# S5 state read-out: four tile buffers, two of them in the idle `hn` tensor, and the output matmuls issued once per group of four tiles

A Trainium2 kernel in raw Bass, reviewed for correctness before it was run.

## The reference

~~~python
import math
import jax, jax.numpy as jnp
from jax import lax
import numpy as np
D_MODEL = 1024
BATCH = 1
SEQ = 256
DEPTH = 2
D_MIX = D_MODEL
D_MLSTM = D_MIX // 2
D_S5 = D_MIX - D_MLSTM
MLSTM_HEADS = 4
MLSTM_HEAD_DIM = D_MLSTM // MLSTM_HEADS
MLSTM_CHUNK = 64
CONV_WIDTH = 4
S5_GROUP = 16
S5_GROUPS = D_S5 // S5_GROUP
S5_STATE = 64
D_FF_DENSE = 2816
N_EXPERTS = 8
TOP_K = 2
D_FF_EXPERT = 3584
N_DENSE = (DEPTH + 1) // 2
N_MOE = DEPTH // 2
RMS_EPS = 1e-6
PROJ_SPLITS = (D_MLSTM, 2 * D_MLSTM, 3 * D_MLSTM, 4 * D_MLSTM,
               4 * D_MLSTM + MLSTM_HEADS, 4 * D_MLSTM + 2 * MLSTM_HEADS)
PROJ_COLS = 4 * D_MLSTM + 2 * MLSTM_HEADS + D_S5
kernel_name = "hybrid_mlstm_s5_moe_trunk"
def rmsnorm(x, g):
    xf = x.astype(jnp.float32)
    y = xf * lax.rsqrt(jnp.mean(xf * xf, axis=-1, keepdims=True) + RMS_EPS)
    return (y * g.astype(jnp.float32)).astype(x.dtype)
def causal_dwconv(x, w):
    c = x.shape[-1]
    return lax.conv_general_dilated(
        x, w[:, None, :].astype(x.dtype), window_strides=(1,),
        padding=((w.shape[0] - 1, 0),),
        dimension_numbers=("NWC", "WIO", "NWC"), feature_group_count=c)
def _mlstm_chunk(carry, xs):
    c_state, n_state, m_state = carry
    q, k, v, lf, li = xs
    L = q.shape[2]
    b = jnp.cumsum(lf, axis=-1)
    causal = jnp.tril(jnp.ones((L, L), dtype=bool))
    log_d = jnp.where(causal, b[..., :, None] - b[..., None, :] + li[..., None, :], -jnp.inf)
    m_inter = b + m_state[..., None]
    m_t = jnp.maximum(m_inter, jnp.max(log_d, axis=-1))
    d = jnp.exp(log_d - m_t[..., None])
    inter = jnp.exp(m_inter - m_t)
    s = jnp.einsum('bhtd,bhsd->bhts', q, k) * d
    num = jnp.einsum('bhts,bhse->bhte', s, v) + inter[..., None] * jnp.einsum('bhtd,bhde->bhte', q, c_state)
    den = jnp.sum(s, axis=-1) + inter * jnp.einsum('bhtd,bhd->bht', q, n_state)
    h = num / jnp.maximum(jnp.abs(den), jnp.exp(-m_t))[..., None]
    b_end = b[..., -1]
    log_w = b_end[..., None] - b + li
    m_new = jnp.maximum(b_end + m_state, jnp.max(log_w, axis=-1))
    w = jnp.exp(log_w - m_new[..., None])
    decay = jnp.exp(b_end + m_state - m_new)
    c_new = decay[..., None, None] * c_state + jnp.einsum('bhs,bhsd,bhse->bhde', w, k, v)
    n_new = decay[..., None] * n_state + jnp.einsum('bhs,bhsd->bhd', w, k)
    return (c_new, n_new, m_new), h
def mlstm(q, k, v, li, lf):
    B, S, H, dh = q.shape
    nc = S // MLSTM_CHUNK
    to_chunks = lambda t: t.reshape(B, nc, MLSTM_CHUNK, H, dh).transpose(1, 0, 3, 2, 4)
    g_chunks = lambda t: t.reshape(B, nc, MLSTM_CHUNK, H).transpose(1, 0, 3, 2)
    init = (jnp.zeros((B, H, dh, dh), jnp.float32), jnp.zeros((B, H, dh), jnp.float32),
            jnp.zeros((B, H), jnp.float32))
    _, h = lax.scan(_mlstm_chunk, init,
                    (to_chunks(q), to_chunks(k), to_chunks(v), g_chunks(lf), g_chunks(li)))
    return h.transpose(1, 0, 3, 2, 4).reshape(B, S, H, dh)
def s5_ssm(u, a_re, a_im, log_dt, b_re, b_im, c_re, c_im, d_skip):
    S = u.shape[1]
    dt = jnp.exp(log_dt)[:, None]
    mag = jnp.exp(a_re * dt)
    ab_re = mag * jnp.cos(a_im * dt)
    ab_im = mag * jnp.sin(a_im * dt)
    lam2 = a_re * a_re + a_im * a_im
    z_re = ab_re - 1.0
    f_re = (z_re * a_re + ab_im * a_im) / lam2
    f_im = (ab_im * a_re - z_re * a_im) / lam2
    bb_re = f_re[..., None] * b_re - f_im[..., None] * b_im
    bb_im = f_re[..., None] * b_im + f_im[..., None] * b_re
    bu_re = jnp.einsum('gph,bsgh->bsgp', bb_re, u)
    bu_im = jnp.einsum('gph,bsgh->bsgp', bb_im, u)
    shape_a = (1, S) + ab_re.shape
    a_seq_re = jnp.broadcast_to(ab_re[None, None], shape_a)
    a_seq_im = jnp.broadcast_to(ab_im[None, None], shape_a)
    def combine(e1, e2):
        a1r, a1i, b1r, b1i = e1
        a2r, a2i, b2r, b2i = e2
        return (a2r * a1r - a2i * a1i, a2r * a1i + a2i * a1r,
                a2r * b1r - a2i * b1i + b2r, a2r * b1i + a2i * b1r + b2i)
    _, _, x_re, x_im = lax.associative_scan(combine, (a_seq_re, a_seq_im, bu_re, bu_im), axis=1)
    y = (jnp.einsum('ghp,bsgp->bsgh', c_re, x_re) - jnp.einsum('ghp,bsgp->bsgh', c_im, x_im)
         + d_skip * u)
    return y
def hybrid_mixer(h, w_in, conv_qk, b_igate, b_fgate, norm_mlstm, a_re, a_im, log_dt,
                 b_re, b_im, c_re, c_im, d_skip, w_glu, norm_s5, w_out):
    B, S, _ = h.shape
    f32 = jnp.float32
    proj = h @ w_in
    q_pre, k_pre, v, o_pre, i_pre, f_pre, u = jnp.split(proj, PROJ_SPLITS, axis=-1)
    qk = jax.nn.silu(causal_dwconv(jnp.concatenate([q_pre, k_pre], axis=-1), conv_qk)).astype(f32)
    hd = (B, S, MLSTM_HEADS, MLSTM_HEAD_DIM)
    q = qk[..., :D_MLSTM].reshape(hd)
    k = qk[..., D_MLSTM:].reshape(hd) * (MLSTM_HEAD_DIM ** -0.5)
    vv = v.astype(f32).reshape(hd)
    li = i_pre.astype(f32) + b_igate.astype(f32)
    lf = jax.nn.log_sigmoid(f_pre.astype(f32) + b_fgate.astype(f32))
    hm = mlstm(q, k, vv, li, lf)
    hm = hm * lax.rsqrt(jnp.mean(hm * hm, axis=-1, keepdims=True) + RMS_EPS)
    hm = hm.reshape(B, S, D_MLSTM) * norm_mlstm.astype(f32)
    hm = jax.nn.sigmoid(o_pre.astype(f32)) * hm
    ug = u.astype(f32).reshape(B, S, S5_GROUPS, S5_GROUP)
    ys = s5_ssm(ug, a_re.astype(f32), a_im.astype(f32), log_dt.astype(f32),
                b_re.astype(f32), b_im.astype(f32), c_re.astype(f32), c_im.astype(f32),
                d_skip.astype(f32).reshape(S5_GROUPS, S5_GROUP)).reshape(B, S, D_S5)
    g = jax.nn.gelu(ys)
    ys = g * jax.nn.sigmoid(g @ w_glu.astype(f32))
    ys = ys * lax.rsqrt(jnp.mean(ys * ys, axis=-1, keepdims=True) + RMS_EPS) * norm_s5.astype(f32)
    mixed = jnp.concatenate([hm, ys], axis=-1).astype(h.dtype)
    return mixed @ w_out
def swiglu(x, w_gate, w_up, w_down):
    return (jax.nn.silu(x @ w_gate) * (x @ w_up)) @ w_down
def moe_swiglu(x, w_router, b_router, w_gate, w_up, w_down):
    B, S, D = x.shape
    xt = x.reshape(B * S, D)
    logits = (xt @ w_router).astype(jnp.float32) + b_router.astype(jnp.float32)
    top_v, top_i = lax.top_k(logits, TOP_K)
    gates = jax.nn.softmax(top_v, axis=-1)
    combine = jnp.einsum('tk,tke->te', gates, jax.nn.one_hot(top_i, N_EXPERTS, dtype=jnp.float32))
    out = jnp.zeros_like(xt)
    for e in range(N_EXPERTS):
        out = out + combine[:, e:e + 1].astype(xt.dtype) * swiglu(xt, w_gate[e], w_up[e], w_down[e])
    return out.reshape(B, S, D)
def setup_inputs(seed: int = 0) -> dict:
    key = jax.random.key(seed)
    ks = jax.random.split(key, 32)
    f32 = jnp.float32
    nrm = lambda k, shape, scale: jax.random.normal(k, shape, f32) * scale
    n_idx = jnp.arange(S5_STATE, dtype=f32)
    return {
        "x": nrm(ks[0], (BATCH, SEQ, D_MODEL), 1.0),
        "norm_mix": 1.0 + nrm(ks[1], (DEPTH, D_MODEL), 0.02),
        "w_in": nrm(ks[2], (DEPTH, D_MODEL, PROJ_COLS), D_MODEL ** -0.5),
        "conv_qk": nrm(ks[3], (DEPTH, CONV_WIDTH, 2 * D_MLSTM), CONV_WIDTH ** -0.5),
        "b_igate": nrm(ks[4], (DEPTH, MLSTM_HEADS), 0.1),
        "b_fgate": jnp.linspace(3.0, 6.0, MLSTM_HEADS, dtype=f32)[None, :] + nrm(ks[5], (DEPTH, MLSTM_HEADS), 0.1),
        "norm_mlstm": 1.0 + nrm(ks[6], (DEPTH, D_MLSTM), 0.02),
        "s5_a_re": -0.5 + nrm(ks[7], (DEPTH, S5_GROUPS, S5_STATE), 1e-3),
        "s5_a_im": jnp.pi * n_idx + nrm(ks[8], (DEPTH, S5_GROUPS, S5_STATE), 1e-3),
        "s5_log_dt": jax.random.uniform(ks[9], (DEPTH, S5_GROUPS), f32, math.log(1e-3), math.log(1e-1)),
        "s5_b_re": nrm(ks[10], (DEPTH, S5_GROUPS, S5_STATE, S5_GROUP), (2 * S5_GROUP) ** -0.5),
        "s5_b_im": nrm(ks[11], (DEPTH, S5_GROUPS, S5_STATE, S5_GROUP), (2 * S5_GROUP) ** -0.5),
        "s5_c_re": nrm(ks[12], (DEPTH, S5_GROUPS, S5_GROUP, S5_STATE), (2 * S5_STATE) ** -0.5),
        "s5_c_im": nrm(ks[13], (DEPTH, S5_GROUPS, S5_GROUP, S5_STATE), (2 * S5_STATE) ** -0.5),
        "s5_d": nrm(ks[14], (DEPTH, D_S5), 1.0),
        "w_glu": nrm(ks[15], (DEPTH, D_S5, D_S5), D_S5 ** -0.5),
        "norm_s5": 1.0 + nrm(ks[16], (DEPTH, D_S5), 0.02),
        "w_out": nrm(ks[17], (DEPTH, D_MIX, D_MODEL), D_MIX ** -0.5),
        "norm_ffn": 1.0 + nrm(ks[18], (DEPTH, D_MODEL), 0.02),
        "ffn_w_gate": nrm(ks[19], (N_DENSE, D_MODEL, D_FF_DENSE), D_MODEL ** -0.5),
        "ffn_w_up": nrm(ks[20], (N_DENSE, D_MODEL, D_FF_DENSE), D_MODEL ** -0.5),
        "ffn_w_down": nrm(ks[21], (N_DENSE, D_FF_DENSE, D_MODEL), D_FF_DENSE ** -0.5),
        "moe_w_router": nrm(ks[22], (N_MOE, D_MODEL, N_EXPERTS), D_MODEL ** -0.5),
        "moe_b_router": nrm(ks[23], (N_MOE, N_EXPERTS), 0.01),
        "moe_w_gate": nrm(ks[24], (N_MOE, N_EXPERTS, D_MODEL, D_FF_EXPERT), D_MODEL ** -0.5),
        "moe_w_up": nrm(ks[25], (N_MOE, N_EXPERTS, D_MODEL, D_FF_EXPERT), D_MODEL ** -0.5),
        "moe_w_down": nrm(ks[26], (N_MOE, N_EXPERTS, D_FF_EXPERT, D_MODEL), D_FF_EXPERT ** -0.5),
        "norm_final": 1.0 + nrm(ks[27], (D_MODEL,), 0.02),
    }
def reference(x, norm_mix, w_in, conv_qk, b_igate, b_fgate, norm_mlstm, s5_a_re, s5_a_im,
              s5_log_dt, s5_b_re, s5_b_im, s5_c_re, s5_c_im, s5_d, w_glu, norm_s5, w_out,
              norm_ffn, ffn_w_gate, ffn_w_up, ffn_w_down, moe_w_router, moe_b_router,
              moe_w_gate, moe_w_up, moe_w_down, norm_final):
    for l in range(DEPTH):
        hn = rmsnorm(x, norm_mix[l])
        x = x + hybrid_mixer(hn, w_in[l], conv_qk[l], b_igate[l], b_fgate[l], norm_mlstm[l],
                             s5_a_re[l], s5_a_im[l], s5_log_dt[l], s5_b_re[l], s5_b_im[l],
                             s5_c_re[l], s5_c_im[l], s5_d[l], w_glu[l], norm_s5[l], w_out[l])
        hn = rmsnorm(x, norm_ffn[l])
        j = l // 2
        if l % 2 == 0:
            x = x + swiglu(hn, ffn_w_gate[j], ffn_w_up[j], ffn_w_down[j])
        else:
            x = x + moe_swiglu(hn, moe_w_router[j], moe_b_router[j], moe_w_gate[j],
                               moe_w_up[j], moe_w_down[j])
    return rmsnorm(x, norm_final)
_drawn_inputs = setup_inputs
def setup_inputs(seed=0):
    import zlib
    import numpy as np
    out = dict(_drawn_inputs(seed))
    spreads = {}
    factors = {'b_igate': 64.0,
     'norm_mlstm': 11.494,
     's5_a_re': 64.0,
     'norm_s5': 2.74,
     'moe_b_router': 18.227,
     'norm_final': 9.656,
     's5_b_re': 3.091,
     's5_b_im': 2.904,
     's5_c_re': 2.935,
     's5_c_im': 2.73,
     'norm_ffn': 4.871}
    for name, (base, spread) in spreads.items():
        noise = np.random.default_rng([zlib.crc32(name.encode()), seed]).standard_normal(out[name].shape)
        drawn = base * np.exp(spread * noise) if base else spread * noise
        out[name] = __import__('jax').numpy.asarray(drawn.astype(out[name].dtype))
    for name, factor in factors.items():
        out[name] = (out[name] * factor).astype(out[name].dtype)
    return out
~~~

## The kernel before

This version passed the check below.

Parts that the change does not touch are left out, as marked.

~~~python
from contextlib import ExitStack
import math
import numpy as np
import concourse.bass as bass
from concourse import mybir
F32 = mybir.dt.float32
F32R = mybir.dt.float32r
I32 = mybir.dt.int32
ALU = mybir.AluOpType
ACT = mybir.ActivationFunctionType
AX = mybir.AxisListType.X
P = 128
SEQ, DM = 256, 1024
NT = SEQ // P
KT = DM // P
DEPTH = 2
DH = 128
NH = 4
DML = NH * DH
DS5 = DM - DML
CW = 4
GP = 16
NS = 64
NG = DS5 // GP
CT = DS5 // P
PAIRS = NG // 2
PPC = PAIRS // CT
FD = 2816
FT = FD // P
NE = 8
FE = 3584
GW = 512
NJ = FE // GW
EPS = 1e-6
IF0 = 4 * DML
U0 = IF0 + 2 * NH
F_ROW = 32
QK = 2 * DML // P
CHUNK = 8 * 512
RING = 5
HALF = CHUNK // 2
MRING = 7
PART = HALF // 2
FIRST = 7
SPLIT = 7
PER_ITEM = 6 * NJ
SPLITS = 2 * PER_ITEM
def item_halves():
    order = []
    for j in range(NJ):
        kinds = [("g", j), ("u", j)] + ([("d", j - 1)] if j else [])
        order += [(k, i, h) for k, i in kinds for h in range(2)]
    return order + [("d", NJ - 1, h) for h in range(2)]
SCATTER = (0, 1, 6, 7)
def part_no(kind, j, z=0):
    return 2 * item_halves().index((kind, j, z // 2)) + z % 2
def ffn_parts():
    order = []
    for f in range(FT):
        order += [("fg", f), ("fu", f)] + ([("fd", f - 1)] if f else [])
    return order + [("fd", FT - 1)]
def after_part(n):
    return n + 1 + SPLIT
TWO_PI = 2.0 * math.pi
PI_A = 6.28125
PI_B = float(np.float32(np.round((TWO_PI - PI_A) * 2.0**21) / 2.0**21))
PI_C = TWO_PI - PI_A - PI_B
ROUND_INT = 1.5 * 2.0**23
ROUND_12 = 1.5 * 2.0**11
SIN_SCALE = 6.283185
ROOTS = 2 * NT + 2
NEG = -1.0e30
PICK = 3.0e38
GELU_A = 0.044715
GELU_B = math.sqrt(2.0 / math.pi)
VEC_ROWS = [("norm_mix", KT), ("conv", CW * QK), ("norm_mlstm", NH), ("s5_d", CT), ("norm_s5", CT), ("norm_ffn", KT)]
VEC_PER = sum(n for _, n in VEC_ROWS)
def vec_col(l, name, i=0):
    at = l * VEC_PER
    for n, rows in VEC_ROWS:
        if n == name:
            return at + i
        at += rows
    raise KeyError(name)
def mixer_steps(l):
    proj = {0: [("if", l)], 2: [("qk", l, 0)], 4: [("qk", l, 1)], 6: [("qk", l, 2)], 8: [("qk", l, 3)],
            10: [("v", l, 0)], 11: [("tr", l)], 12: [("v", l, 1)], 14: [("o", l, 0)], 15: [("o", l, 1)]}
    return proj
def mixer_tail(l):
    order = [("mu", l, 0), ("mu", l, 1), ("sc", l, 0), ("sc", l, 1), ("z", l, 0), ("z", l, 1), ("num", l, 0),
             ("mu", l, 2), ("sc", l, 2), ("num", l, 1), ("mu", l, 3), ("sc", l, 3), ("num", l, 2), ("os", l, 0, 0),
             ("ss", l), ("num", l, 3), ("os", l, 0, 1), ("os", l, 1, 0), ("os", l, 1, 1)]
    return order + [("hmT", l, i) for i in range(2)] + [("oh", l, t, c) for t in range(NT) for c in range(2)]
def products():
    out = [(("vec",), "V", 0), (("s5p",), "V", 1)]
# ... lines 96 to 110 left out
    for l in range(DEPTH):
# ... lines 112 to 119 left out
        for i in range(PAIRS):
# ... lines 121 to 123 left out
            if i + 4 < PAIRS:
                lo(("bu", l, i + 4), "V")
            if i % PPC == PPC - 1:
                out.append((("y", l, i // PPC), "Y", 6 + y % 2))
                y += 1
        for n in mixer_tail(l):
# ... lines 130 to 140 left out
        else:
            out.append((("logits",), "A", 5))
            out.append((("router",), "V", 4))
            out.append((("pos",), "V", 5))
    return out
class Banks:
    def __init__(self):
# ... lines 148 to 157 left out
def chunk_plan():
    plan = []
    for l in range(DEPTH):
        plan += [("u", l), ("q", l), ("k", l), ("v", l), ("o", l), ("glu", l), ("out", l, 0), ("out", l, 1)]
        if l == 0:
            for j in range((FD + GW - 1) // GW):
                plan += [("fg", j), ("fu", j), ("fd", j)]
    return plan
def trunk_kernel(nc, x, norm_mix, w_in, conv_qk, b_igate, b_fgate, norm_mlstm, s5_a_re, s5_a_im, s5_log_dt,
                 s5_b_re, s5_b_im, s5_c_re, s5_c_im, s5_d, w_glu, norm_s5, w_out, norm_ffn, ffn_w_gate,
# ... lines 168 to 173 left out
    with ctx:
        def sb(name, shape, dt=F32):
            return ctx.enter_context(nc.sbuf_tensor(name, shape, dt))
        def sem(name):
            return ctx.enter_context(nc.semaphore(name))
# ... lines 179 to 181 left out
        x_res = sb("x_res", [P, NT, DM])
        hn = sb("hn", [P, NT, DM])
        hnT = sb("hnT", [P, KT, SEQ])
        hnT_end = nc.sbuf_base
# ... lines 186 to 195 left out
        s5p = sb("s5p", [P, 3, DEPTH, PAIRS])
        bT = sb("bT", [P, 2, CT, P])
        cT = sb("cT", [P, 3, CT, P])
        fac = sb("fac", [P, 24, PAIRS])
        w_if = sb("w_if", [P, KT, F_ROW + NH])
        w_rt = sb("w_rt", [P, KT, NE])
        b_rt = sb("b_rt", [P, NE])
        b_if = sb("b_if", [NH, DEPTH, 2])
        small = sb("small", [P, 64])
        at = [0]
        def carve(shape, base=None):
            n = int(np.prod(shape))
            a = at[0] if base is None else base
            if base is None:
                at[0] += n
            assert a + n <= 20000, (a, n)
            v = arena[:, a:a + n]
            letters = "abcd"[:len(shape)]
            if len(shape) > 1:
                v = v.rearrange(f"p ({' '.join(letters)}) -> p {' '.join(letters)}",
                                **{k: s for k, s in zip(letters[1:], shape[1:])})
            return v
        qk_pre = carve([QK, SEQ + CW - 1])
        turn = carve([3, 2, SEQ])
        phase = carve([2, 2, SEQ])
        shared = at[0]
        qk = carve([QK, SEQ])
        v_aug = carve([NT, NH, DH + 1])
        o_gate = carve([NT, DML])
        uT = carve([CT, SEQ])
        gT = carve([CT, SEQ])
        ysT = carve([CT, SEQ])
        hm = carve([NT, NH, DH])
        trig = carve([2, 2, 3, SEQ])
        rot = carve([2, 2, SEQ])
        drive = carve([2, SEQ])
        state = carve([2, SEQ])
        back = carve([2, 2, 2, SEQ])
        mix_end = at[0]
        mixT = hn[:, :, :].rearrange("p t d -> p (t d)").rearrange("p (k t) -> p k t", t=SEQ)
        sbase = mix_end - 2 * 2 * 2 * SEQ
        dec = carve([2, SEQ + P], sbase)
        scr = carve([2, SEQ + P], sbase + 2 * (SEQ + P))
        gates = hm[0:NH, :, :, :].rearrange("p a b c -> p (a b c)") \
            .rearrange("p (r t) -> p r t", r=4)
        pbase = mix_end - 8 * SEQ - 2 * SEQ - 2 * SEQ - 4 * SEQ
        b_raw = sb("b_raw", [P, 2, PAIRS, GP])
        c_raw = sb("c_raw", [P, 2, CT, NS])
        b_blk = carve([2, PAIRS, 2, GP], pbase)
        b_tmp = carve([4, PAIRS, GP], pbase + 4 * PAIRS * GP)
        c_dup = carve([2, CT, 2, NS], pbase + 8 * PAIRS * GP)
        vec_rows = carve([P], 0)
        s5_rows = carve([P], P)
        dt_rows = carve([2], 2 * P)
        assert pbase + 8 * PAIRS * GP + 4 * CT * NS <= mix_end
        ring_flat = ring[:, :, :].rearrange("p s n -> p (s n)")
        m_ring = [ring_flat[:, s * HALF:(s + 1) * HALF] for s in range(MRING)]
        split_bytes = 4 * SPLIT * PART
        w_hi = nc.alloc_sbuf_tensor_at("w_hi", [P, SPLIT, PART], F32R, offset=arena_end - 2 * split_bytes)
        w_lo = nc.alloc_sbuf_tensor_at("w_lo", [P, SPLIT, PART], F32R, offset=arena_end - split_bytes)
        assert KT * SEQ <= QK * (SEQ + CW - 1) and 4 * (20000 - shared - 3 * SEQ) >= 2 * split_bytes
        spare = arena[:, 0:DM]
        hnT_hi = nc.alloc_sbuf_tensor_at("hnT_hi", [P, KT, SEQ], F32R, offset=arena_end - 4 * 20000)
        hnT_lo = nc.alloc_sbuf_tensor_at("hnT_lo", [P, KT, SEQ], F32R, offset=hnT_end - 4 * KT * SEQ)
        hn_at = hnT_end - 4 * KT * SEQ - 4 * NT * DM
        f_hid_hi = nc.alloc_sbuf_tensor_at("f_hid_hi", [P, 3, SEQ], F32R, offset=hn_at)
        f_hid_lo = nc.alloc_sbuf_tensor_at("f_hid_lo", [P, 3, SEQ], F32R, offset=hn_at + 4 * 3 * SEQ)
        f_silu = carve([2, SEQ], shared)
        f_hid = carve([SEQ], shared + 2 * SEQ)
        hidT_at = arena_end - 2 * split_bytes - 8 * GW
        hidT_hi = nc.alloc_sbuf_tensor_at("hidT_hi", [P, GW // P, P], F32R, offset=hidT_at)
        hidT_lo = nc.alloc_sbuf_tensor_at("hidT_lo", [P, GW // P, P], F32R, offset=hidT_at + 4 * GW)
        xe_hi = nc.alloc_sbuf_tensor_at("xe_hi", [P, KT, P], F32R, offset=hnT_end - 8 * KT * P)
        xe_lo = nc.alloc_sbuf_tensor_at("xe_lo", [P, KT, P], F32R, offset=hnT_end - 4 * KT * P)
        def behind(shape, a):
            n = int(np.prod(shape))
            v = ring_flat[:, MRING * HALF + a:MRING * HALF + a + n]
            return v if len(shape) == 1 else v.rearrange("p (a b) -> p a b", a=shape[0])
        e_silu = behind([2, GW], 0)
        e_hid = behind([3, GW], 1024)
# ... lines 276 to 289 left out
        ps = [ctx.enter_context(nc.psum_tensor(f"ps{i}", [P, 512], F32)) for i in range(8)]
# ... lines 291 to 323 left out
        tile_done = sem("tile_done")
        back_used = sem("back_used")
        conv_ready = sem("conv_ready")
        qk_ready = sem("qk_ready")
# ... lines 328 to 363 left out
        def bank(name):
            return ps[banks.at[name][3]]
        def arrived(eng, name):
            if name[0] == "y":
                eng.wait_ge(back_used, PAIRS * name[1] + PPC * (name[2] + 1))
            else:
                eng.wait_ge(product_ready, banks.at[name][0])
        def wait_drained(eng, name):
            _, who, n, _ = banks.at[name]
            eng.wait_ge(drained[who], n)
        def open_bank(eng, name):
            if banks.before[name]:
                wait_drained(eng, banks.before[name])
        def chunk(name):
            return ring[:, chunk_no[name] % RING, :]
        def chunk_wait(eng, name):
            n = chunk_no[name]
            eng.wait_ge(ring_full[n % RING], 16 * (n // RING + 1))
        def wait_unused(eng, c):
            kind, i = c[0], c[1]
            if kind in ("fg", "fu", "fd"):
                f = min((i + 1) * GW // P, FT) - 1
                eng.wait_ge(ffn_lo, f_parts.index((kind, f)) + 1)
                return
            last = {"u": ("u", i, 1), "q": ("qk", i, 1), "k": ("qk", i, 3), "v": ("v", i, 1), "o": ("o", i, 1),
                    "glu": ("z", i, 1), "out": ("oh", i, NT - 1, c[-1])}[kind]
            arrived(eng, last)
        f_parts = ffn_parts()
        def ffn_raw(n):
# ... lines 393 to 395 left out
            if kind == "fd":
                return chunk((kind, j))[:, i * DM:(i + 1) * DM]
            return v3(chunk((kind, j))[:, 0:KT * width], KT)[:, :, i * P:(i + 1) * P]
        def ffn_split(n, w):
            part = w[:, n % SPLIT, :]
            return part if f_parts[n][0] == "fd" else v3(part, KT)
        halves = item_halves()
        place = {c: m for m, c in enumerate(halves)}
# ... lines 404 to 406 left out
        def raw_part(q):
            return m_ring[q // 2 % MRING][:, q % 2 * PART:(q % 2 + 1) * PART]
        def part_used(eng, it, kind, j, z=3):
            eng.wait_ge(split_used, it * SPLITS + (part_no(kind, j, z) + 1))
        def v3(ap, k):
            return ap.rearrange("p (k n) -> p k n", k=k)
        block = ctx.enter_context(nc.Block())
        @block.sync
        def _(sp):
# ... lines 416 to 454 left out
            for n, c in enumerate(plan):
                if n == 0:
                    continue
                if n >= RING:
                    wait_unused(sp, plan[n - RING])
# ... lines 460 to 510 left out
            for t in range(NT):
                sp.wait_ge(fin_ready, t + 1)
                sp.dma_start(out[0, t * P:(t + 1) * P, :], hn[:, t, :]).then_inc(s_out, 16)
            sp.wait_ge(s_out, 16 * NT)
        @block.gpsimd
# ... lines 516 to 576 left out
        def _(act):
# ... lines 578 to 638 left out
            def mixer(l):
# ... lines 640 to 653 left out
                for i in range(PAIRS):
# ... lines 655 to 683 left out
                    if i % PPC == 1 and i > PPC:
                        gelu_square(l, i // PPC - 1)
                    if i % PPC == 3 and i > PPC:
                        gelu_tanh(l, i // PPC - 1)
                    if i % 2 == 1 and i // 2 + 2 < PAIRS // 2:
                        trig_pair(l, i // 2 + 2)
# ... lines 690 to 726 left out
            for l in range(DEPTH):
# ... lines 728 to 739 left out
                if l == 0:
                    for j in range(4):
                        wait_drained(act, ("xT", 0, 1, j))
                        k = slice(2 * j, 2 * j + 2)
                        nc.scalar.activation(hnT_hi[:, k, :], hnT[:, k, :], ACT.Copy).then_inc(ffn_x_hi, 1)
                    for n in range(SPLIT, len(f_parts) + SPLIT):
# ... lines 746 to 799 left out
        def _(dve):
            V = nc.vector
# ... lines 802 to 811 left out
            def norm_scale(before, meanwhile=None):
                for t in range(NT):
                    if t == NT - 1 and meanwhile:
                        meanwhile()
                    dve.wait_ge(rs_ready, before + t + 1)
                    V.tensor_scalar(hn[:, t, :], x_res[:, t, :], small[:, t:t + 1], None,
                                    ALU.mult).then_inc(hn_ready, 1)
            def xT(l, what):
# ... lines 820 to 826 left out
            def prep_factors(l):
                a_re, a_im = s5p[:, 0, l, :], s5p[:, 1, l, :]
                F = lambda i: fac[:, i, :]
# ... lines 830 to 861 left out
            def prep_blocks(l):
                F = lambda i: fac[:, i, :]
# ... lines 864 to 868 left out
                V.tensor_tensor(b_tmp[:, 1], b_raw[:, 1], f_im, ALU.mult)
                V.tensor_tensor(b_tmp[:, 2], b_raw[:, 1], f_re, ALU.mult)
                link(V.tensor_tensor(b_tmp[:, 3], b_raw[:, 0], f_im, ALU.mult))
                for g in range(2):
                    r = slice(NS * g, NS * g + NS)
                    V.tensor_tensor(b_blk[r, 0, :, g, :], b_tmp[r, 0], b_tmp[r, 1], ALU.subtract)
                    ins = V.tensor_tensor(b_blk[r, 1, :, g, :], b_tmp[r, 2], b_tmp[r, 3], ALU.add)
                ins.then_inc(blk_ready, 1)
                for g in range(2):
                    ins = V.tensor_copy(c_dup[:, :, :, g, :].rearrange("p a b c -> p (a b) c"),
                                        c_raw[:, :, :, :].rearrange("p a b c -> p (a b) c"))
                ins.then_inc(blk_ready, 1)
                link(V.memset(cT[:, :, :, :], 0.0))
            def prep_c(l):
                for i, n in enumerate(("c_re", "c_im")):
                    arrived(dve, (n, l))
                    src = bank((n, l))[:, :].rearrange("p (k g c) -> p k g c", g=2, c=GP)
                    for g in range(2):
                        r = slice(NS * g, NS * g + NS)
                        for m, sign in ((0, 1.0), (1, -1.0)) if i == 0 else ((2, -1.0),):
                            dst = cT[r, m, :, :].rearrange("p a b -> p (a b)") \
                                .rearrange("p (k g c) -> p k g c", g=2, c=GP)[:, :, g, :]
                            ins = V.tensor_scalar(dst, src[r, :, g, :], sign, None, ALU.mult)
                    ins.then_inc(drained["V"], 1)
            def s5_tile(l, i):
                n = l * PAIRS + i
                b, k = (i // 2) % 2, i % 2
                dve.wait_ge(trig_ready, n // 2 + 1)
                arrived(dve, ("bu", l, i))
                bu = v3(bank(("bu", l, i))[:, :], 2)
                V.tensor_tensor(rot[:, 0, :, :], bu, trig[:, b, k, 0:2, :], ALU.mult)
                ins = V.tensor_tensor(rot[:, 1, :, :], bu, trig[:, b, k, 1:3, :], ALU.mult)
                ins.then_inc(drained["V"], 1)
                wait_drained(dve, ("bu", l, i))
                V.tensor_tensor(drive[:, 0, :], rot[:, 0, 0, :], rot[:, 0, 1, :], ALU.add)
                link(V.tensor_tensor(drive[:, 1, :], rot[:, 1, 1, :], rot[:, 1, 0, :], ALU.subtract))
                decay = fac[:, 19, i:i + 1].to_broadcast([P, SEQ])
                V.tensor_tensor_scan(state[:, 0, :], decay, drive[:, 0, :], 0.0, ALU.mult, ALU.add)
                link(V.tensor_tensor_scan(state[:, 1, :], decay, drive[:, 1, :], 0.0, ALU.mult, ALU.add))
                if n >= 2:
                    dve.wait_ge(back_used, n - 1)
                V.tensor_tensor(back[:, n % 2, 0, :, :], state[:, :, :], trig[:, b, k, 0:2, :], ALU.mult)
                V.tensor_tensor(back[:, n % 2, 1, :, :], state[:, :, :], trig[:, b, k, 1:3, :],
                                ALU.mult).then_inc(tile_done, 1)
            def y_tile(l, c):
                arrived(dve, ("y", l, c))
                col = vec_col(l, "s5_d", c)
                V.scalar_tensor_tensor(out=ysT[:, c, :], in0=uT[:, c, :], scalar=vec[:, col:col + 1],
                                       in1=bank(("y", l, c))[:, 0:SEQ], op0=ALU.mult,
                                       op1=ALU.add).then_inc(drained["Y"], 1)
            def gelu_inner(l, c):
                dve.wait_ge(y_in, CT * l + c + 1)
                link(V.tensor_scalar(gT[:, c, :], gT[:, c, :], GELU_A, 1.0, ALU.mult, ALU.add))
                V.tensor_tensor(gT[:, c, :], gT[:, c, :], ysT[:, c, :], ALU.mult).then_inc(y_tanh, 1)
            def gelu_outer(l, c):
                dve.wait_ge(y_ready, CT * l + c + 1)
                V.scalar_tensor_tensor(out=gT[:, c, :], in0=gT[:, c, :], scalar=1.0, in1=ysT[:, c, :],
                                       op0=ALU.add, op1=ALU.mult).then_inc(glu_ready, 1)
            def conv(l, m):
                wait_drained(dve, ("qk", l, m))
                for w in range(CW):
                    for k in (2 * m, 2 * m + 1):
                        col = vec_col(l, "conv", w * QK + k)
                        src = qk_pre[:, k, w:w + SEQ]
                        if w == 0:
                            ins = V.tensor_scalar(qk[:, k, :], src, vec[:, col:col + 1], None, ALU.mult)
                        else:
                            ins = V.scalar_tensor_tensor(out=qk[:, k, :], in0=src, scalar=vec[:, col:col + 1],
                                                         in1=qk[:, k, :], op0=ALU.mult, op1=ALU.add)
                    if w < CW - 1:
                        link(ins)
                ins.then_inc(conv_ready, 1)
            def gate_start(l):
                G = lambda i: gates[:, i, :]
                arrived(dve, ("if", l))
                rows = bank(("if", l))
                V.tensor_copy(G(3), rows[0:NH, 0:SEQ])
                V.tensor_copy(G(0), rows[F_ROW:F_ROW + NH, 0:SEQ]).then_inc(drained["V"], 1)
                wait_drained(dve, ("if", l))
                link(V.tensor_scalar(G(0), G(0), b_if[:, l, 1:2], None, ALU.add))
                V.scalar_tensor_tensor(out=G(1), in0=G(0), scalar=-1.0, in1=G(0), op0=ALU.mult,
                                       op1=ALU.min).then_inc(g_in, 1)
            def gate_sums(l):
                G = lambda i: gates[:, i, :]
# ... lines 953 to 980 left out
            def head_out(l, h):
# ... lines 982 to 995 left out
                for t in range(NT):
                    ins = V.tensor_tensor_reduce(out=rot[:, 0, 0, t * P:(t + 1) * P], in0=hm[:, t, h, :],
                                                 in1=hm[:, t, h, :], scale=1.0, scalar=0.0, op0=ALU.mult,
                                                 op1=ALU.add, accum_out=small[:, 16 + t * NH + h:17 + t * NH + h])
                return ins
            def mixer_pads():
                V.memset(qk_pre[:, :, 0:CW - 1], 0.0)
# ... lines 1003 to 1030 left out
            for t in range(NT):
                norm_sum(t, hn[:, t, :])
            norm_scale(0)
            dve.wait_ge(s_par, 16 * (2 * len(VEC_ROWS) + 5))
# ... lines 1035 to 1044 left out
            for l in range(DEPTH):
# ... lines 1046 to 1050 left out
                for i in range(PAIRS):
                    s5_tile(l, i)
                    c = i // PPC - 1
                    if c >= 0 and i % PPC == 1:
                        y_tile(l, c)
                    if c >= 0 and i % PPC == 2:
                        gelu_inner(l, c)
                    if c >= 0 and i % PPC == 3:
                        gelu_outer(l, c)
                    if i == 3:
# ... lines 1061 to 1156 left out
            R = lambda i: rt[:, i, :, :]
# ... lines 1158 to 1192 left out
            O = lambda i: over[:, i, :]
# ... lines 1194 to 1225 left out
            def take_tokens(it):
                for half, b in ((0, 5), (1, 2)):
                    dve.wait_ge(e_gather, it * 2 + (half + 1))
                    k = slice(4 * half, 4 * half + 4)
                    w = vec[:, gcol + 4 * half:gcol + 4 * half + 4].unsqueeze(2).to_broadcast([P, 4, P])
                    V.tensor_tensor(xe[:, k, :], v3(ps[b][:, :], 4), w, ALU.mult).then_inc(xe_steps, 1)
# ... lines 1232 to 1254 left out
            def item(it, first=False):
                for q in range(SPLITS):
# ... lines 1257 to 1272 left out
                    if q >= FIRST or not first:
                        low(it, q)
            choose(slice(0, 1))
            item(0, first=True)
            with dve.Fori(1, NE) as e:
# ... lines 1278 to 1283 left out
            for t in range(NT):
                add_out_tile(n_over + NE, t)
                dve.wait_ge(v_add, (n_over + NE) * 4 + (2 * t - 2))
                norm_sum(t, hn[:, t, :])
            dve.wait_ge(s_gfin, 16)
            for t in range(NT):
                dve.wait_ge(rs_ready, ROOTS * DEPTH + t + 1)
                V.scalar_tensor_tensor(out=hn[:, t, :], in0=x_res[:, t, :], scalar=small[:, t:t + 1], in1=gfin,
                                       op0=ALU.mult, op1=ALU.mult).then_inc(fin_ready, 1)
        @block.tensor
        def _(pe):
            M = nc.tensor.matmul
            def done(ins):
                ins.then_inc(product_ready, 1)
            def prep(l):
                pe.wait_ge(blk_ready, 2 * l + 1)
                for i, n in enumerate(("b_re", "b_im")):
                    open_bank(pe, (n, l))
                    for c in range(CT):
                        ins = nc.tensor.transpose(bank((n, l))[:, c * P:(c + 1) * P],
                                                  b_blk[:, i, PPC * c:PPC * c + PPC, :, :]
                                                  .rearrange("p a b c -> p (a b c)"), ident[:, :])
                    done(ins)
                pe.wait_ge(blk_ready, 2 * l + 2)
                for i, n in enumerate(("c_re", "c_im")):
                    open_bank(pe, (n, l))
                    for c in range(CT):
                        ins = nc.tensor.transpose(bank((n, l))[:, c * P:(c + 1) * P],
                                                  c_dup[:, i, c, :, :].rearrange("p a b -> p (a b)"), ident[:, :])
                    done(ins)
            def norm(l, what):
                pe.wait_ge(hn_ready, (2 * l + what + 1) * NT)
                for j in range(4):
                    n = ("xT", l, what, j)
                    open_bank(pe, n)
                    for k in range(2):
                        for t in range(NT):
                            a = (2 * j + k) * P
                            ins = nc.tensor.transpose(bank(n)[:, k * SEQ + t * P:k * SEQ + (t + 1) * P],
                                                      hn[:, t, a:a + P], ident[:, :])
                    done(ins)
            def have_hnT(l, what):
                for j in range(4):
                    wait_drained(pe, ("xT", l, what, j))
            def channels(name, w, cols, last_of=None):
                open_bank(pe, name)
                for i, a in enumerate(cols):
                    for k in range(KT):
                        ins = M(bank(name)[:, i * SEQ:(i + 1) * SEQ], w[:, k, a:a + P], hnT[:, k, :],
                                start=(k == 0), stop=(k == KT - 1))
                return ins
            def mixer(l):
                have_hnT(l, 0)
# ... lines 1337 to 1342 left out
                def bu(i):
                    n = ("bu", l, i)
                    open_bank(pe, n)
                    c, j = divmod(i, PPC)
                    r = slice(32 * j, 32 * j + 32)
                    for m in range(2):
                        ins = M(bank(n)[:, m * SEQ:(m + 1) * SEQ], bT[r, m, c, :], uT[r, c, :], start=True, stop=True)
                    done(ins)
                wait_drained(pe, ("u", l, 1))
                wait_drained(pe, ("b_im", l))
                for i in range(4):
                    bu(i)
                for i in range(PAIRS):
                    for n in mixer_steps(l).get(i, []):
                        if n[0] == "if":
                            pe.wait_ge(s_wif, 32 * (l + 1))
                            open_bank(pe, n)
                            for k in range(KT):
                                ins = M(bank(n)[0:F_ROW + NH, 0:SEQ], w_if[:, k, :], hnT[:, k, :],
                                        start=(k == 0), stop=(k == KT - 1))
                            done(ins)
                        elif n[0] == "tr":
                            pe.wait_ge(gate_rows, l + 1)
                            open_bank(pe, n)
                            for m, src in enumerate((3, 0)):
                                for t in range(NT):
                                    a = (2 * m + t) * NH
                                    ins = nc.tensor.transpose(bank(n)[:, a:a + NH],
                                                              gates[:, src, t * P:(t + 1) * P], ident[0:NH, 0:NH])
                            done(ins)
                        elif n[0] == "qk":
                            c = ("q" if n[2] < 2 else "k", l)
                            chunk_wait(pe, c)
                            a = (n[2] % 2) * 2 * P
                            done(channels(n, v3(chunk(c), KT), (a, a + P)))
                        else:
                            chunk_wait(pe, (n[0], l))
                            open_bank(pe, n)
                            for k in range(KT):
                                ins = M(bank(n)[:, :], hnT[:, k, n[2] * P:(n[2] + 1) * P],
                                        v3(chunk((n[0], l)), KT)[:, k, :], start=(k == 0), stop=(k == KT - 1))
                            done(ins)
                    if i + 4 < PAIRS:
                        bu(i + 4)
                    n = l * PAIRS + i
                    c, j = divmod(i, PPC)
                    if j == 0:
                        open_bank(pe, ("y", l, c))
                    if i == 0:
                        wait_drained(pe, ("c_im", l))
                    pe.wait_ge(tile_done, n + 1)
                    r = slice(32 * j, 32 * j + 32)
                    for q, (m, a, b) in enumerate(((0, 0, 0), (1, 0, 1), (2, 1, 0), (2, 1, 1))):
                        ins = M(bank(("y", l, c))[r, 0:SEQ], cT[:, m, c, 32 * j:32 * j + 32], back[:, n % 2, a, b, :],
                                start=(q == 0), stop=(q == 3))
                    ins.then_inc(back_used, 1)
                for n in mixer_tail(l):
                    kind = n[0]
                    if kind == "mu":
                        open_bank(pe, n)
                        done(M(bank(n)[:, 0:SEQ], head_pick[:, n[2], :], gate_max[:, :], start=True, stop=True))
                    elif kind == "sc":
                        h = n[2]
                        if h == 0:
                            pe.wait_ge(qk_ready, 4 * (l + 1))
                        open_bank(pe, n)
                        M(bank(n)[:, 0:SEQ], qk[:, NH + h, 0:P], qk[:, h, :], start=True, stop=True)
                        done(M(bank(n)[:, SEQ:SEQ + P], qk[:, NH + h, P:SEQ], qk[:, h, P:SEQ], start=True, stop=True))
                    elif kind == "num":
                        h = n[2]
                        open_bank(pe, n)
                        wait_drained(pe, ("sc", l, h))
                        num = v3(bank(n)[:, :], 2)
                        s = scr[:, h % 2, :]
                        M(num[:, 0, 0:DH + 1], s[:, 0:P], v_aug[:, 0, h, :], start=True, stop=True)
                        M(num[:, 1, 0:DH + 1], s[:, P:SEQ], v_aug[:, 0, h, :], start=True, stop=False)
                        done(M(num[:, 1, 0:DH + 1], s[:, SEQ:], v_aug[:, 1, h, :], start=False, stop=True))
                    elif kind == "z":
                        if n[2] == 0:
                            chunk_wait(pe, ("glu", l))
                            pe.wait_ge(glu_ready, CT * (l + 1))
                        w = v3(chunk(("glu", l))[:, 0:DS5 * CT], CT)
                        open_bank(pe, n)
                        for m in range(2):
                            a = (2 * n[2] + m) * P
                            for k in range(CT):
                                ins = M(bank(n)[:, m * SEQ:(m + 1) * SEQ], w[:, k, a:a + P], gT[:, k, :],
                                        start=(k == 0), stop=(k == CT - 1))
                        done(ins)
                    elif kind == "ss":
                        pe.wait_ge(squares_s5, l + 1)
                        open_bank(pe, n)
                        for t in range(NT):
                            for c in range(CT):
                                ins = M(bank(n)[:, t:t + 1], gT[:, c, t * P:(t + 1) * P], ones[:, 0:1],
                                        start=(c == 0), stop=(c == CT - 1))
                        done(ins)
                    elif kind == "hmT":
                        if n[2] == 0:
                            pe.wait_ge(hm_ready, l + 1)
                        open_bank(pe, n)
                        for k in range(2):
                            for t in range(NT):
# ... lines 1446 to 1448 left out
                    else:
# ... lines 1450 to 1456 left out
                        chunk_wait(pe, ("out", l, c))
                        open_bank(pe, n)
                        for k in range(4):
                            ins = M(bank(n)[:, :], mixT[:, k0 + k, t * P:(t + 1) * P],
# ... lines 1461 to 1468 left out
            for l in range(DEPTH):
# ... lines 1470 to 1476 left out
                if l == 0:
                    def down(f):
# ... lines 1479 to 1482 left out
                        for t in range(NT):
                            h_hi = f_hid_hi[:, f % 3, t * P:(t + 1) * P]
                            h_lo = f_hid_lo[:, f % 3, t * P:(t + 1) * P]
                            for c in range(2):
                                if f == 0:
                                    open_bank(pe, ("ffn", t, c))
                                y = bank(("ffn", t, c))[:, :]
                                cols = slice(512 * c, 512 * c + 512)
                                M(y, h_hi, hi[:, cols], start=(f == 0), stop=False)
                                M(y, h_lo, hi[:, cols], start=False, stop=False)
# ... lines 1493 to 1497 left out
                    for f in range(FT):
                        open_bank(pe, ("gu", f))
                        for m, c in enumerate(("fg", "fu")):
                            n = f_parts.index((c, f))
# ... lines 1502 to 1516 left out
            pe.wait_ge(s_rt_in, 32)
            open_bank(pe, ("logits",))
            for k in range(KT):
                ins = M(bank(("logits",))[0:NE, 0:SEQ], w_rt[:, k, :], hnT[:, k, :], start=(k == 0),
                        stop=(k == KT - 1))
            done(ins)
            open_bank(pe, ("router",))
            wait_drained(pe, ("logits",))
            for t in range(NT):
# ... lines 1526 to 1528 left out
            pe.wait_ge(route_mask, 1)
            open_bank(pe, ("pos",))
            b = bank(("pos",))
            M(b[:, 0:NE], lower[:, :], rt[:, 6, 0, :], start=True, stop=True)
# ... lines 1533 to 1536 left out
            def gather(it):
                pe.wait_ge(v_pick, it + 1)
                for half, b in ((0, 5), (1, 2)):
                    for k in range(4):
                        a = (4 * half + k) * P
                        for t in range(NT):
                            ins = M(ps[b][:, k * P:(k + 1) * P], hn[:, t, a:a + P], pick[:, t, :],
                                    start=(t == 0), stop=(t == NT - 1))
                    ins.then_inc(e_gather, 1)
# ... lines 1546 to 1564 left out
            def down(it, j):
                pe.wait_ge(v_hT, it * NJ + (j + 1))
                for z in range(4):
                    q = part_no("d", j, z)
                    pe.wait_ge(lo_ready, it * SPLITS + (q + 1))
                    for n in range(2):
                        y = ps[6 + n][:, :]
                        cols = slice(512 * n, 512 * n + 512)
                        M(y, hidT_hi[:, z, :], w_hi[:, q % SPLIT, cols], start=(j == 0 and z == 0), stop=False)
                        M(y, hidT_lo[:, z, :], w_hi[:, q % SPLIT, cols], start=False, stop=False)
# ... lines 1575 to 1618 left out
_INS = ['x', 'norm_mix', 'w_in', 'conv_qk', 'b_igate', 'b_fgate', 'norm_mlstm', 's5_a_re', 's5_a_im', 's5_log_dt',
# ... lines 1620 to 1622 left out
_OUTS = [((1, SEQ, DM), 'float32')]
def kernel(**inputs):
# ... lines 1625 to 1630 left out
    for name in _INS:
        a = _np.ascontiguousarray(inputs[name])
        arrays[f"in_{name}_dram"] = a
        args.append(nc.dram_tensor(f"in_{name}_dram", a.shape, _mybir.dt.from_np(a.dtype), kind="ExternalInput").ap())
    for i, (shape, dtype) in enumerate(_OUTS):
        dt = _mybir.dt.from_np(_np.dtype(dtype))
        args.append(nc.dram_tensor(f"out_{i}_dram", shape, dt, kind="ExternalOutput").ap())
# ... lines 1638 to 1642 left out
~~~

## The change

The change deepens the buffer between the Vector engine's S5 tiles and TensorE from two slots to four, taking the two extra slots from `hn`, which is idle once its transposes have been taken. TensorE then handles the four tiles of one output bank together. It walks the four accumulation steps outermost and the four 32-column output strips innermost, so consecutive matmuls fall on different column tiles of the array. The Vector engine may run further ahead, and TensorE waits once per group instead of once per tile.

~~~diff
--- before.py
+++ after.py
@@ -231,8 +231,11 @@
         drive = carve([2, SEQ])
         state = carve([2, SEQ])
         back = carve([2, 2, 2, SEQ])
         mix_end = at[0]
+        back_hn = hn[:, :, :].rearrange("p t d -> p (t d)").rearrange("p (s a b t) -> p s a b t", s=2, a=2, b=2)
+        def back_slot(n):
+            return back[:, n % 4] if n % 4 < 2 else back_hn[:, n % 4 - 2]
         mixT = hn[:, :, :].rearrange("p t d -> p (t d)").rearrange("p (k t) -> p k t", t=SEQ)
         sbase = mix_end - 2 * 2 * 2 * SEQ
         dec = carve([2, SEQ + P], sbase)
         scr = carve([2, SEQ + P], sbase + 2 * (SEQ + P))
@@ -904,12 +907,13 @@
                 link(V.tensor_tensor(drive[:, 1, :], rot[:, 1, 1, :], rot[:, 1, 0, :], ALU.subtract))
                 decay = fac[:, 19, i:i + 1].to_broadcast([P, SEQ])
                 V.tensor_tensor_scan(state[:, 0, :], decay, drive[:, 0, :], 0.0, ALU.mult, ALU.add)
                 link(V.tensor_tensor_scan(state[:, 1, :], decay, drive[:, 1, :], 0.0, ALU.mult, ALU.add))
-                if n >= 2:
-                    dve.wait_ge(back_used, n - 1)
-                V.tensor_tensor(back[:, n % 2, 0, :, :], state[:, :, :], trig[:, b, k, 0:2, :], ALU.mult)
-                V.tensor_tensor(back[:, n % 2, 1, :, :], state[:, :, :], trig[:, b, k, 1:3, :],
+                if n >= 4:
+                    dve.wait_ge(back_used, n - 3)
+                slot = back_slot(n)
+                V.tensor_tensor(slot[:, 0, :, :], state[:, :, :], trig[:, b, k, 0:2, :], ALU.mult)
+                V.tensor_tensor(slot[:, 1, :, :], state[:, :, :], trig[:, b, k, 1:3, :],
                                 ALU.mult).then_inc(tile_done, 1)
             def y_tile(l, c):
                 arrived(dve, ("y", l, c))
                 col = vec_col(l, "s5_d", c)
@@ -1385,18 +1389,21 @@
                     if i + 4 < PAIRS:
                         bu(i + 4)
                     n = l * PAIRS + i
                     c, j = divmod(i, PPC)
-                    if j == 0:
-                        open_bank(pe, ("y", l, c))
-                    if i == 0:
+                    if j < PPC - 1:
+                        continue
+                    open_bank(pe, ("y", l, c))
+                    if c == 0:
                         wait_drained(pe, ("c_im", l))
                     pe.wait_ge(tile_done, n + 1)
-                    r = slice(32 * j, 32 * j + 32)
                     for q, (m, a, b) in enumerate(((0, 0, 0), (1, 0, 1), (2, 1, 0), (2, 1, 1))):
-                        ins = M(bank(("y", l, c))[r, 0:SEQ], cT[:, m, c, 32 * j:32 * j + 32], back[:, n % 2, a, b, :],
-                                start=(q == 0), stop=(q == 3))
-                    ins.then_inc(back_used, 1)
+                        for g in range(PPC):
+                            r = slice(32 * g, 32 * g + 32)
+                            ins = M(bank(("y", l, c))[r, 0:SEQ], cT[:, m, c, 32 * g:32 * g + 32],
+                                    back_slot(n - j + g)[:, a, b, :], start=(q == 0), stop=(q == 3))
+                            if q == 3:
+                                ins.then_inc(back_used, 1)
                 for n in mixer_tail(l):
                     kind = n[0]
                     if kind == "mu":
                         open_bank(pe, n)
~~~

## The check

The check is the build for the chip, then a run in the instruction-level simulator with its race detector on. The run must end, and the outputs must be finite and agree with the reference within bounds. The ways it can end:

A. it passes
B. a data race: two accesses to the same memory (SBUF, PSUM or DRAM) that nothing orders, a PSUM bank conflict among them
C. a semaphore race: a wait that different increments can meet, or an increment or clear that is not ordered with a wait and can change what the wait sees
D. deadlock or hang: instructions wait on each other for ever, whether the build finds the cycle, the simulator stops, or the run times out
E. NaN or inf turns up in an output or on the way
F. wrong values: finite, but they differ from the reference by more than the check allows
G. a read of memory that was never written or still holds another tile's data, or an access out of bounds
H. the build refuses the kernel: no space, an operand or instruction that the hardware rules do not allow, or a check of the builder such as low-precision accumulation
I. the chip stops the program with an error

## The review, before the run

**Slot reuse.** Tile n writes `back_slot(n)`, whose last reader is strip g = n%4 of the previous group. `back_used` rises once per strip at q == 3, so that strip's increment brings it to n-4+1 = n-3. This is exactly `dve.wait_ge(back_used, n - 3)`. Strip g's earlier reads (q = 0..2) come first in TensorE order. At the layer change, n = 16 waits for 13 and layer 0 left 16.

**Data into TensorE.** `tile_done >= n + 1` at j = 3 covers all four tiles. `n - j` is 16l+4c, a multiple of four, so `back_slot(n - j + g)` names slot g. Both halves of a slot are written before the increment, so no unwritten bytes are read.

**Counts for `y`.** Four increments per group keep `PAIRS * l + PPC * (c + 1)` correct. They are the last four matmuls, so `y_tile` sees a finished bank.

**`hn` as storage.**
- Shape: 2·1024 = 2·2·2·256.
- Earlier readers are the `xT` transposes. Tile 2 writes `hn` only after `arrived(dve, ("bu", l, i))`, a later TensorE product.
- `f_hid_hi` and `f_hid_lo` also lie in `hn`, but layer 1's norm rewrites that area first.
- Later writers go through `mixT`. The `hmT` half and the gated S5 half follow products (`hmT`, `z`) issued after group 3, and `z` also needs `glu_ready`. Group 3's reads are therefore finished.
- The remaining exposure is an unshown scratch use of `hn` inside the loop. The visible scratch goes to `rot` and the arena.

**Aliases of the old slots.** `c_dup` covers slot 0, and `dec`/`scr` cover slots 0 and 1. Tile 16l still uses slot 0, and the tail still begins after all `y` matmuls.

**PSUM.** Four accumulation groups are now open in one bank: start for g = 0..3, then the accumulating passes. Each writes its own 32 partitions `r`. The Trainium skill's page "PSUM — Partial Sum Buffer" says a starting matmul clears bits only in the quadrants it writes, so g = 1 does not disturb g = 0. It also allows different column tiles into one bank. Each strip keeps its addition order. Opening the bank at j = 3 instead of j = 0 only delays the wait.

**Deadlock.** TensorE's products and `bu` calls wait for no more tiles than before: step i used to need `tile_done` i and now needs 4·(i//4). The one tighter edge is tile 4k, which now needs TensorE step 4k-1 instead of 4k-2.
- Steps 3 and 7 add only `bu(7)` and `bu(11)`. If the low products rotate over four banks, their previous holders are `bu(3)` and `bu(7)`. These are drained in tiles 3 and 7, before the blocked write.
- Step 11 adds `tr` and `bu(15)`, whose previous bank holders would be `bu(11)` and `qk` 3. Neither needs tile 12.
- `tr` also waits for `gate_rows`. The Vector engine must now finish the gate work by iteration 11, where iteration 12 was still possible before. The gate input is product 0, and `tr` sits at step 11 apparently to leave slack, but the calling lines are not shown.
- `y_tile(0)` at tile 5 needs group 0, which needs tiles 0..3. The activation chain behind it needs nothing later.

**Build.** Partial indexing such as `back[:, n % 4]` has a precedent in `b_tmp[:, 1]`. The `continue` skips only the `y` part, because `mixer_tail` lies outside that loop. Operand shapes and output partitions are as before. All Vector operands start at partition 0.

**Least trusted places:** the `gate_rows` wait ahead of group 2, then the interleaved starts in one bank, then unshown uses of `hn`.

Chances: A 0.80, B 0.05, C 0.01, D 0.06, E 0.01, F 0.04, G 0.01, H 0.02, I 0.00.

Forecast: A.

## The result

The version passed the check. It also gave the right result on a Trainium2 chip.

## Which parts matter

Each of these was run through the same check:

- the change without its part at lines 908 to 911 (from `if n >= 2:`) of the kernel before: deadlocked ("DeadlockException: Deadlock detected! / simulate(): machine quiescent with 25 timeline(s) still parked — deadlock: /   core 0 I-10717: parked on DeviceAcquire { device: Engine { engine: Activation, component: WAIT_STAGE }, role: OTHER, parts: DeviceParts { mask: 65535, mode: 0 } }")
- the change without its part at lines 1389 to 1398 (from `if j == 0:`) of the kernel before: failed with a data race ("RaceCondition: Single-core race (core 0) / WRITE(arena) without proper synchronization with prior op READ(arena) which is PE instruction #113, but this WRITE is only synchronized with PE instructions through #88. / Prior Instruction I-5879 :  PE Matmult wait:S[tile_done]>=3 out=[dt.float32@ps6_set+32768:[[512, 32], [1, 256]]] in=[dt.float32@arena_set+17952:[[20000, 128], [1, 256]], dt.float32@cT_set+64:[[1536, 128], [1, 32]]] start_tensor_calc=True stop_tensor_calc=False tile_size=(128, 32) tile_position=(0, 64) ")

## Why

**The two halves agree on one slot map.** Vector tile n writes `back_slot(n)`. TensorE reads `back_slot(n - j + g)` at j = 3, where `n - j` is 16l + 4c, a multiple of four, so strip g reads slot g. `pe.wait_ge(tile_done, n + 1)` asks for 4, 8, 12 and 16 in layer 0, so all four tiles have been written before any strip of the group is read.

The run without the TensorE half shows what a mismatch costs. The old reader takes `back[:, n % 2]`, so tile 2 reads slot 0. The printed read fits: `wait:S[tile_done]>=3` and `tile_position=(0, 64)` give n = 2, j = 2. Summing the carves puts `back` at element 17952, the offset in `arena_set+17952`. The next Vector writer of that slot is tile 4, whose wait on `back_used` asks for 1, the end of tile 0's reads. The detector says the write is ordered only through PE instruction #88, while the read is #113.

**The wait constant is exact.** Slot n % 4 was last read for tile n - 4, and that strip's last matmul raises `back_used` to n - 3. A group is released only when its fourth tile exists, so tile 7 may ask for no more than the four increments of group 0, and 7 - 3 = 4. With `n - 2`, tile 7 would ask for 5 while group 1 waits for tile 7, which is a deadlock. With `n - 4`, tile 4 would ask `back_used` for 0 and could overwrite slot 0 under its reader. Neither was run.

The run without the Vector half shows the deadlock side. In code order, tile 2 first meets `dve.wait_ge(back_used, n - 1)`, which asks for 1, and only afterwards raises `tile_done` to 3. On TensorE, the first increment of `back_used` stands behind the wait for `tile_done >= 4`. So Vector waits for TensorE, and TensorE for Vector, with `tile_done` at 2. The message names a parked Activation instruction among 25 timelines; how that one joins the chain is not shown.

**Counts for `y`.** `if q == 3:` gives one increment per strip and four per group, on the last pass. `arrived` asks for `PPC * (name[2] + 1)` within a layer, so `y_tile` sees finished sums. One increment per group would have left tile 5 waiting for 2 with only 1 available; not run.

**Four sums open in one bank.** Each strip writes 32 partitions, `slice(32 * g, 32 * g + 32)`, starting on a multiple of 32. The Trainium skill's page "PSUM — Partial Sum Buffer" says that a starting matmul clears written-bits only in the quadrants it writes. The start for g = 1 therefore leaves the bits of g = 0 set, and passes q = 1 to 3 add. Two strips within one quadrant would have lost a partial sum; not run.

**`hn` as storage.** Tile 2 is the first to write it. `arrived(dve, ("bu", l, i))` waits for a product that TensorE issues after the `xT` transposes, so those reads are over. The later `mixT` writes lie in omitted lines. The detector accepted the whole program, but no run tests this ordering alone.

**Not settled.** The two partial runs show that the halves need each other. They do not isolate the interleaved starts, the choice of `hn`, or the slack before the `gate_rows` wait at step 11. Nothing shows whether the change saved time.

## On a chip

The version gave the right result on a Trainium2 chip, so neither its written-bit behaviour nor its slot ordering showed a fault there. A simulator pass alone leaves open whether silicon clears the bits per bank and quadrant as these interleaved sums need; the page "PSUM — Partial Sum Buffer" reports that as measured on trn2. Nothing shown says how many chip runs were made.

## The review in hindsight

The forecast was right. The deciding step was the slot count: "that strip's increment brings it to n-4+1 = n-3", set against the line `dve.wait_ge(back_used, n - 3)`. With it came the check that `n - j` is a multiple of four, so that both engines name the same slot. The two partial runs fail exactly where one side of that pairing is missing.

The deadlock section compared each TensorE step's requirement before and after the change. It found the single tighter edge, "tile 4k, which now needs TensorE step 4k-1 instead of 4k-2". This narrowed the search to steps 3, 7 and 11. The bank argument there rests on a stated condition, and the `gate_rows` slack on lines not shown. The review marked both as such, and the pass closes them for this program.

It did not go on to say that a larger constant would deadlock. Tile 7 would have shown it, since it needs exactly the four increments that group 0 gives. This is an omission rather than a wrong step. The PSUM section found the property that makes the interleaved starts legal, one strip per quadrant.

## What to carry to other kernels

When a consumer is changed from one tile at a time to groups of G, check that the producer has at least G slots, that each of its waits covers the last reader of the slot it is about to write, and that its wait for the last tile of a group asks for no more than the previous groups release. Change slot index and wait on both engines together: here one half alone deadlocked and the other half alone raced. When several sums are open in one PSUM bank with their starts interleaved, check that no two share a 32-partition quadrant on trn2, unless their columns are disjoint and only the first matmul issued there starts.
